# A change to a kernel

A Trainium2 kernel in Tile for eight cores. Each change is traced through the code before it is run; then its result is given, and at the end why.

## The inputs

From the reference program:

~~~python
D_MODEL = 2048
BATCH = 1
SEQ = 256
DEPTH = 2
N_MEM = 256
GRID_W = 64
HEAD_DIM = 128
MIX_WIDTH = D_MODEL
MEM_HEADS = 4
MEM_WIDTH = MEM_HEADS * HEAD_DIM
TOK_WIDTH = MIX_WIDTH - MEM_WIDTH
CHUNK = 128
A_GROUPS = TOK_WIDTH // HEAD_DIM
A_GROUP_DIM = HEAD_DIM
Q_HEADS = TOK_WIDTH // HEAD_DIM
KV_HEADS = 4
Q_PER_KV = Q_HEADS // KV_HEADS
KV_WIDTH = KV_HEADS * HEAD_DIM
Q_BLOCK = 128
ROPE_THETA = 10000.0
ROPE_PAIRS = HEAD_DIM // 4
D_FF = ((8 * D_MODEL // 3 + 255) // 256) * 256
N_MIXERS = 2
N_A = (DEPTH + 1) // 2
N_B = DEPTH // 2
EPS = 1e-6
kernel_name = "hybrid_gmlp_axial_gqa_memory_encoder"
_drawn_inputs = setup_float32
def setup_float32(seed: int = 0) -> dict:
    key = jax.random.key(0)
    ks = jax.random.split(key, 20)
    f32 = jnp.float32
    def nrm(k, shape, fan_in):
        return jax.random.normal(k, shape, f32) * (fan_in ** -0.5)
    def gain(k, shape):
        return 1.0 + 0.02 * jax.random.normal(k, shape, f32)
    return {
        "x": jax.random.normal(ks[0], (BATCH, SEQ, D_MODEL), f32),
        "mem": jax.random.normal(ks[1], (BATCH, N_MEM, D_MODEL), f32),
        "g_mix": gain(ks[2], (DEPTH, D_MODEL)),
        "g_ffn": gain(ks[3], (DEPTH, D_MODEL)),
        "w_in_a": nrm(ks[4], (N_A, D_MODEL, 2 * TOK_WIDTH + MEM_WIDTH), D_MODEL),
        "g_v_a": gain(ks[5], (N_A, TOK_WIDTH)),
        "w_spatial": nrm(ks[6], (N_A, A_GROUPS, CHUNK, CHUNK), CHUNK),
        "b_spatial": 0.02 * jax.random.normal(ks[7], (N_A, A_GROUPS, CHUNK), f32),
        "w_in_b": nrm(ks[8], (N_B, D_MODEL, TOK_WIDTH + 2 * KV_WIDTH + MEM_WIDTH), D_MODEL),
        "g_q_b": gain(ks[9], (N_B, HEAD_DIM)),
        "g_k_b": gain(ks[10], (N_B, HEAD_DIM)),
        "g_mem": gain(ks[11], (DEPTH, D_MODEL)),
        "w_mem_kv": nrm(ks[12], (DEPTH, D_MODEL, 2 * MEM_WIDTH), D_MODEL),
        "g_mq": gain(ks[13], (DEPTH, HEAD_DIM)),
        "g_mk": gain(ks[14], (DEPTH, HEAD_DIM)),
        "w_out": nrm(ks[15], (DEPTH, MIX_WIDTH, D_MODEL), MIX_WIDTH),
        "w_gate_up": nrm(ks[16], (DEPTH, D_MODEL, 2 * D_FF), D_MODEL),
        "w_down": nrm(ks[17], (DEPTH, D_FF, D_MODEL), D_FF),
    }
def setup_float32(seed=0):
    import zlib
    import numpy as np
    out = dict(_drawn_inputs(seed))
    spreads = {}
    factors = {'g_mix': 3.162,
     'g_ffn': 3.025,
     'g_v_a': 4.681,
     'b_spatial': 4.845,
     'g_q_b': 8.0,
     'g_k_b': 8.0,
     'g_mem': 8.0,
     'g_mq': 8.0,
     'g_mk': 8.0}
    for name, (base, spread) in spreads.items():
        noise = np.random.default_rng([zlib.crc32(name.encode()), seed]).standard_normal(out[name].shape)
        drawn = base * np.exp(spread * noise) if base else spread * noise
        out[name] = __import__('jax').numpy.asarray(drawn.astype(out[name].dtype))
    for name, factor in factors.items():
        out[name] = (out[name] * factor).astype(out[name].dtype)
    return out
def setup_inputs():
    return {k: jnp.asarray(v).astype(jnp.bfloat16) for k, v in setup_float32(0).items()}
~~~

## The kernel

This version passes the check below. Parts that the changes do not touch are left out, as marked.

~~~python
import numpy as np
import concourse.bass as bass
from concourse import mybir
from concourse.masks import make_identity
AX = ("core_a", "core_b", "hbm")
GROUPS = [list(range(8))]
BF = mybir.dt.bfloat16
F32 = mybir.dt.float32
H = mybir.dt.float16
AF = mybir.ActivationFunctionType
ALU = mybir.AluOpType
EPS = 1e-6
PACE_US = 2.4
DEP = mybir.DependencyInfo(mybir.DependencyClass.Sync, mybir.DependencyReason.DATA)
D = 2048
FF = 5632
FL = FF // 8
CH = ((0, 384), (384, 320))
FT = ((0, 128), (128, 128), (256, 128), (384, 112), (496, 112), (608, 96))
def input_shard_spec():
    return {
        "x": (None, None, AX),
        "mem": (None, None, AX),
        "g_mix": (None, AX),
        "g_ffn": (None, AX),
        "w_out": (None, None, AX),
        "w_down": (None, None, AX),
        "w_mem_kv": (None, AX, None),
        "g_mem": (None, AX),
    }
def rope_tables():
    t = np.arange(256)
    freqs = 10000.0 ** (-np.arange(32, dtype=np.float32) / 32)
    ar = (t // 64).astype(np.float32)[:, None] * freqs
    ac = (t % 64).astype(np.float32)[:, None] * freqs
    ang = np.concatenate([ar, ac], axis=-1)
    tab = np.stack([np.cos(ang), np.sin(ang)], axis=1)
    return tab.astype(np.float32)
def kernel(tc, ins, outs):
    nc = tc.nc
    out = outs[0]
    ve, se, te, gp = nc.vector, nc.scalar, nc.tensor, nc.gpsimd
# ... lines 43 to 59 left out
    ):
        def mm(name="mm"):
            return mmp.tile([128, 512], F32, name=name, tag="mm")
        def tr(cols=512, dt=H):
            return trp.tile([128, cols], dt, name="tr", tag="tr")
        paced = []
        held = []
        def hold(ins):
            held.append(ins)
        def wload(out, in_, us=None):
# ... lines 70 to 77 left out
            for (_, e, prev) in reversed(paced):
                if e <= start - PACE_US:
                    tc.add_manual_dep(d.ins, prev.ins.name, DEP, reason="pace")
                    break
            while held:
                tc.add_manual_dep(d.ins, held.pop().ins.name, DEP, reason="hold")
            paced.append((start, start + us, d))
            return d
        x_own = ap.tile([128, 2, 256], BF, name="x_own", tag="red", bufs=2)
        nc.sync.dma_start(out=x_own[:], in_=ins["x"][0].rearrange("(h p) c -> p h c", p=128))
        rows_a = cp.tile([4, 128], BF, name="rows_a")
        nc.scalar.dma_start(out=rows_a[:], in_=ins["g_mix"].rearrange("l (k p) -> (l k) p", p=128))
        m_own = ap.tile([128, 2, 256], BF, name="m_own", tag="red", bufs=2)
        nc.sync.dma_start(out=m_own[:], in_=ins["mem"][0].rearrange("(h p) c -> p h c", p=128))
        act_warm = cp.tile([128, 1], F32, name="act_warm")
        ve.memset(act_warm[:], 0.0)
        def warm(func):
            se.activation(out=act_warm[:], in_=act_warm[:], func=func)
        warm(AF.Gelu)
        rows_f = cp.tile([4, 128], BF, name="rows_f")
        nc.scalar.dma_start(out=rows_f[:], in_=ins["g_ffn"].rearrange("l (k p) -> (l k) p", p=128))
        rows_m = cp.tile([4, 128], BF, name="rows_m")
        nc.scalar.dma_start(out=rows_m[:], in_=ins["g_mem"].rearrange("l (k p) -> (l k) p", p=128))
        rows_q = cp.tile([4, 128], BF, name="rows_q")
        nc.scalar.dma_start(out=rows_q[0:2, :], in_=ins["g_mq"][:, :])
        nc.scalar.dma_start(out=rows_q[2:4, :], in_=ins["g_mk"][:, :])
        def kview(w):
            return w.rearrange("(k p) c -> p k c", p=128)
        wa = kview(ins["w_in_a"][0])
        w_in_a = wp.tile([128, 16, 640], BF, name="w_in_a", tag="w_in", bufs=1)
        def load_in_a(k0, k1):
            for (o, n, off) in ((0, 256, pid * 192), (256, 256, pid * 192 + 1536), (512, 128, j * 128 + 3072)):
                d = wload(w_in_a[:, k0:k1, o:o + n], wa[:, k0:k1, bass.ds(off, n)])
            return d
        def load_in_b(t, n0, n1):
            wb = kview(ins["w_in_b"][0])
            qs, mq, kk, vv = ((0, 384, j * 384), (384, 128, j * 128 + 2560), (512, 128, j * 128 + 1536), (640, 128, j * 128 + 2048))
            pieces = [(p, k) for k in range(4) for p in (kk, vv)]
            pieces += [(qs, 0), (mq, 0), (mq, 1), (qs, 1), (qs, 2), (qs, 3), (mq, 2), (mq, 3)]
            for (o, n, off), k in pieces[n0:n1]:
                wload(t[:, 4 * k:4 * k + 4, o:o + n], wb[:, 4 * k:4 * k + 4, bass.ds(off, n)])
        def load_kv(l):
            t = wp.tile([128, 2, 1024], BF, name=f"w_kv{l}", tag="w_kv", bufs=1)
            for i in range(2):
                wload(t[:, i, :], ins["w_mem_kv"][l][128 * i:128 * i + 128, :])
            return t
        w_kv = [load_kv(0), None]
        def load_wout(l):
            t = wp.tile([128, 16, 256], BF, name=f"w_out{l}", tag="w_out", bufs=1)
            v = t[:].rearrange("p (r s) c -> p r s c", s=2)
            w = ins["w_out"][l]
            if l == 0:
                tok = w[0:1536, :].rearrange("(r s) c -> s r c", s=192)
                for r in (0, 4):
                    wload(v[:, r:r + 4, 0, :], tok[0:128, r:r + 4])
                wload(v[0:64, :, 1, :], tok[128:192])
                wload(t[64:128].rearrange("p (r s) c -> p r s c", s=2)[:, :, 1, :], w[1536:2048, :].rearrange("(r p) c -> p r c", p=64))
            else:
                v4 = t[:].rearrange("p (j g) c -> p j g c", g=4)
                tok = w[0:1536, :].rearrange("(j g p) c -> p j g c", g=3, p=128)
                for i in range(4):
                    wload(v4[:, i, 0:3, :], tok[:, i])
                wload(v4[:, :, 3, :], w[1536:2048, :].rearrange("(j p) c -> p j c", p=128))
                return t
            return t
        def load_gu(l, ci, gi, kh, ks=(0, 4)):
            src = kview(ins["w_gate_up"][l])
            o, n = CH[ci]
            t = gu[l].get((ci, kh, gi)) or wp.tile([128, 8, 384], BF, name=f"gu{l}_{ci}{gi}{kh}", tag="gu", bufs=7)
            for k in ks:
                wload(t[:, k:k + 4, 0:n], src[:, 8 * kh + k:8 * kh + k + 4, bass.ds(pid * FL + (gi * FF + o), n)])
            gu[l][ci, kh, gi] = t
        GU = [(ci, gi, kh) for ci in range(2) for gi in range(2) for kh in range(2)]
        def load_wd(l):
            src = ins["w_down"][l].rearrange("(r f) c -> f r c", f=FL)
            ts = []
            for i, (o, n) in enumerate(FT):
                t = wp.tile([128, 8, 256], BF, name=f"wd{l}_{i}", tag="wd", bufs=6)
                for r in (0, 4):
                    wload(t[0:n, r:r + 4, :], src[o:o + n, r:r + 4, :])
                ts.append(t)
            return ts
        ident = cp.tile([128, 128], BF, name="ident")
        make_identity(nc, ident[:])
        ident_h = cp.tile([128, 128], H, name="ident_h")
        ve.tensor_copy(out=ident_h[:], in_=ident[:])
        ident_f = cp.tile([128, 128], F32, name="ident_f")
        ve.tensor_copy(out=ident_f[:], in_=ident[:])
        ones = cp.tile([128, 1], BF, name="ones")
        ve.memset(ones[:], 1.0)
        neghalf = cp.tile([128, 8], F32, name="neghalf")
        ve.memset(neghalf[:], -0.5)
        ones8 = cp.tile([128, 8], F32, name="ones8")
        ve.memset(ones8[:], 1.0)
        eps_t = cp.tile([128, 1], F32, name="eps_t")
        ve.memset(eps_t[:], EPS)
        wk = cp.tile([128, 512], BF, name="wk")
        gp.memset(wk[:], 0.5)
        def keep(n):
            p = mm()
            for _ in range(n):
                te.matmul(p[:], lhsT=ident[:], rhs=wk[:], start=True, stop=True)
        def power(o, s, w):
            gp.tensor_tensor(out=o, in0=s, in1=neghalf[:, 0:w], op=ALU.pow)
        def sum8(o, in_, n):
            jk = ap.tile([128, 8], F32, name="jk8", bufs=2)
            ve.tensor_tensor_reduce(out=jk[:], in0=in_, in1=ones8[:], scale=1.0 / n, scalar=EPS, op0=ALU.mult, op1=ALU.add,
                                    accum_out=o)
        evx0 = ap.tile([128, 2, 8, 129], F32, name="evx0")
        evx = [[evx0[:, h] for h in range(2)], [ap.tile([128, 8, 129], F32, name=f"evx1{h}") for h in range(2)]]
        evm = [ap.tile([128, 8, 128], F32, name=f"evm{h}") for h in range(2)]
        eva = [[ap.tile([128, 8, 384], H, name=f"eva{h}{ci}") for ci in range(2)] for h in range(2)]
        evmix = [e[0][:].rearrange("p r f -> p (r f)")[:, 0:2048].rearrange("p (r f) -> p r f", r=8) for e in eva]
        xsel = eva[0][1][:].rearrange("p r f -> p (r f)")[:, 0:2048]
        aT = [[ap.tile([FT[3 * ci][1], 384], H, name=f"aT{h}{ci}") for ci in range(2)] for h in range(2)]
        for h in range(2):
            gp.memset(aT[h][1][96:112, 256:384], 0.0)
        evrv = [ap.tile([128, 8, 1], F32, name=f"evrv{h}") for h in range(2)]
        xT = ap.tile([128, 2, 256], F32, name="xT")
        shared = [t[:] for t in (evx0, *evx[1], *evm, *evrv, *eva[0], *eva[1])]
        with tc.collective(replica_groups=GROUPS, shared_outs=shared, sems=29) as cc:
            nsem = [0]
            def bcast(dst, src, kind="repeat"):
                sem = cc.sems[nsem[0]]
                nsem[0] += 1
                pat = "R p f -> S p R f" if kind == "repeat" else "R p S f -> S p R f"
                inc = cc.remote_dma_broadcast_einops(dst[:], src[:], remote_sem=sem, **{kind: pat})
                cc.wait_inc(sem, inc, acquire=[dst[:]])
            def stats(ev, name, col=128):
                r = ap.tile([128, 1], F32, name=name, bufs=2)
                sum8(r[:], ev[:, :, col], D)
                power(r[:], r[:], 1)
                r2 = ap.tile([128, 1], F32, name=name + "s", bufs=2)
                ve.tensor_scalar(out=r2[:], in0=r[:], scalar1=128.0 ** -0.5, scalar2=None, op0=ALU.mult)
                return r, r2
            def xtile(ev, kt):
                R, i = divmod(kt, 2)
                return ev[:, R, 64 * i:64 * i + 64].bitcast(H)
            def payload():
                t = ap.tile([128, 129], F32, name="pay", bufs=4)
                return t, t[:].bitcast(H)
            def own_stats(own, h, pay_t):
                junk = ap.tile([128, 256], BF, name="junk", bufs=2)
                se.activation(out=junk[:], in_=own[:, h, :], func=AF.Square, accum_out=pay_t[:, 128:129])
            load_in_a(0, 2)
            gT = cp.tile([128, 8], F32, name="gT")
# ... lines 224 to 247 left out
            gM = cp.tile([128, 4], F32, name="gM")
# ... lines 249 to 251 left out
            mgT = ap.tile([128, 2, 2, 256], H, name="mgT")
# ... lines 253 to 255 left out
            mss = ap.tile([128, 2], F32, name="mss")
            for h in range(2):
                junk = ap.tile([128, 256], BF, name="junk", bufs=2)
# ... lines 259 to 261 left out
            def mem_kv(l, h, between=None):
                pk = ap.tile([128, 8, 128], F32, name="pk", tag="pd", bufs=2)
# ... lines 264 to 271 left out
                if l == 0:
                    c = gp.tensor_copy(out=pk[:, :, 96], in_=mss[:, h:h + 1].to_broadcast([128, 8]))
                    if h == 0:
                        tc.add_manual_dep(c.ins, gate.ins.name, DEP, reason="the weights first")
# ... lines 276 to 289 left out
            def mem_send(l, h, pk):
                n = 128 if l else 97
                bcast(evm[h][:, :, 0:n], pk[:, :, 0:n], "rearrange")
# ... lines 293 to 297 left out
            gcomb = cp.tile([128, 2], F32, name="gcomb")
# ... lines 299 to 301 left out
            gqk_m = cp.tile([128, 4], F32, name="gqk_m")
            ve.tensor_copy(out=gqk_m[:], in_=p[:, 0:4])
            ve.tensor_copy(out=gT[:, 4:8], in_=p[:, 4:8])
            ve.tensor_tensor(out=gcomb[:], in0=gqk_m[:, 0:2], in1=gqk_m[:, 2:4], op=ALU.mult)
            rx = [stats(evx[0][h], f"rx{h}") for h in range(2)]
            load_in_a(8, 12)
            load_in_a(12, 14)
# ... lines 309 to 311 left out
            wsp = cp.tile([128, 3, 128], BF, name="wsp")
# ... lines 313 to 315 left out
            brow = cp.tile([2, 128], BF, name="brow")
            nc.sync.dma_start(out=brow[:], in_=ins["b_spatial"][0][bass.ds(g0, 2), :])
            rows_v = cp.tile([1, 192], BF, name="rows_v")
            nc.sync.dma_start(out=rows_v[:], in_=ins["g_v_a"][0][bass.ds(pid * 192, 192)].rearrange("(o f) -> o f", o=1))
            ind_d = nc.inline_tensor(np.repeat(np.eye(2, dtype=np.float32), 128, axis=1), name="ind2")
            ind_f = cp.tile([2, 192], F32, name="ind_f")
# ... lines 322 to 325 left out
            rt = ap.tile([128, 2, 2, 2, 32], F32, name="rt", tag="yt")
            rows_b = cp.tile([1, 2, 128], BF, name="rows_b")
            nc.sync.dma_start(out=rows_b[:, 0, :], in_=ins["g_q_b"][:, :])
            nc.sync.dma_start(out=rows_b[:, 1, :], in_=ins["g_k_b"][:, :])
            gqk = cp.tile([128, 2, 128], BF, name="gqk")
            rtab = cp.tile([128, 3, 2, 2, 128], H, name="rtab")
# ... lines 332 to 336 left out
            row1 = cp.tile([1, 128], BF, name="row1")
            ve.memset(row1[:], 1.0)
            def send_x(h, jt, state, gcol, ev, src):
                if jt == 0:
                    state["pay"] = payload()
                    state["sq"] = ap.tile([128, 2, 128], BF, name="sq", bufs=2)
                pay_t, pay = state["pay"]
                xs = xT[:, jt, 128 * h:128 * h + 128]
                ve.tensor_tensor(out=xs, in0=xs, in1=src, op=ALU.add)
                se.activation(out=state["sq"][:, jt, :], in_=xs, func=AF.Square)
                last = ve.tensor_scalar(out=pay[:, 128 * jt:128 * jt + 128], in0=xs,
                                        scalar1=gT[:, gcol + jt:gcol + jt + 1], scalar2=None, op0=ALU.mult)
                def fin():
                    p = tr(2, F32)
                    for i in range(2):
                        te.matmul(p[:, 0:1], lhsT=state["sq"][:, i, :], rhs=ones[:], start=(i == 0), stop=(i == 1))
                    c = se.activation(out=pay_t[:, 128:129], in_=p[:, 0:1], func=AF.Copy)
                    bcast(ev, pay_t)
                    return c
                return last, fin
            rmem = []
            def mem_sum(l, h, p):
                nc_ = 128 if l else 96
                for R in range(8):
                    te.matmul(p[:, 256 * h:256 * h + 2 * nc_], lhsT=ident_h[:], rhs=evm[h][:, R, 0:nc_].bitcast(H),
                              start=(R == 0), stop=(R == 7))
            def mem_take(l, p=None):
                if not rmem:
                    rmem.extend(stats(evm[h], f"rmem{h}", 96) for h in range(2))
                nc_ = 128 if l else 96
                if p is None:
                    p = mm()
                    for h in range(2):
                        mem_sum(l, h, p)
                ss = ap.tile([128, 2], F32, name="kms", bufs=1)
                vm = ap.tile([128, 2, 2 * nc_ - 128], H, name=f"vm{l}")
                junk = ap.tile([128, 256], BF, name="junk", bufs=2)
                for h in range(2):
                    se.activation(out=junk[:, 0:128], in_=p[:, 256 * h:256 * h + 128], func=AF.Square, scale=rmem[h][1][:],
                                  accum_out=ss[:, h:h + 1])
                se.activation(out=ss[:], in_=ss[:], func=AF.Identity, bias=eps_t[:])
                power(ss[:], ss[:], 2)
                for h in range(2):
                    se.activation(out=vm[:, h, :], in_=p[:, 256 * h + 128:256 * h + 2 * nc_], func=AF.Copy, scale=rmem[h][0][:])
                return p, ss, vm
            def mem_keys(l, p, ss):
                kh = ap.tile([128, 2, 128], H, name="kmh", bufs=1)
                for h in range(2):
                    ve.tensor_scalar(out=kh[:, h, :], in0=p[:, 256 * h:256 * h + 128], scalar1=rmem[h][0][:],
                                     scalar2=ss[:, h:h + 1], op0=ALU.mult, op1=ALU.mult)
                return kh
            def mem_keys_t(l, kh):
                kmT = ap.tile([128, 2, 128], H, name="kmT", bufs=2)
                t = tr()
                for h in range(2):
                    te.transpose(t[:, 128 * h:128 * h + 128], kh[:, h, :], ident_h[:])
                ve.tensor_scalar(out=kmT[:].rearrange("p a b -> p (a b)"), in0=t[:, 0:256], scalar1=gcomb[:, l:l + 1],
                                 scalar2=None, op0=ALU.mult)
                return kmT
            def probs(parts, scs, n):
                sm = ap.tile([128, n], F32, name=f"sm{n}", bufs=2)
                nb = ap.tile([128, n], F32, name=f"nb{n}", bufs=2)
                prs = []
                i = 0
                for s, k in parts:
                    ve.tensor_reduce(out=nb[:, i:i + k], in_=s.rearrange("p (a b) -> p a b", a=k),
                                     axis=mybir.AxisListType.X, op=ALU.max)
                    ve.scalar_tensor_tensor(out=nb[:, i:i + k], in0=nb[:, i:i + k], scalar=-1.0, in1=scs[:, i:i + k],
                                            op0=ALU.mult, op1=ALU.mult)
                    for q in range(k):
                        pr = ap.tile([128, 256], H, name="pr", bufs=4)
                        se.activation(out=pr[:], in_=s[:, 256 * q:256 * q + 256], func=AF.Exp, scale=scs[:, i:i + 1],
                                      bias=nb[:, i:i + 1], accum_out=sm[:, i:i + 1])
                        prs.append(pr)
                        i += 1
                return prs, sm
            def norm_diag(sm, i):
                dg = ap.tile([128, 128], H, name="dg", bufs=4)
                ve.tensor_scalar(out=dg[:], in0=ident_h[:], scalar1=sm[:, i:i + 1], scalar2=None, op0=ALU.mult)
                return dg
            def out_proj(l, h, gcol, other=None, oat=12):
                state = {}
                for jt in range(2):
                    p = mm()
                    for kt in range(16):
                        R, i = divmod(kt, 2)
                        if other and (jt, kt) == (0, oat):
                            other()
                        te.matmul(p[:, 0:128], lhsT=w_out[l][:, kt, 128 * jt:128 * jt + 128],
                                  rhs=evmix[h][:, R, 128 * i:128 * i + 128], start=(kt == 0), stop=(kt == 15))
                    last = send_x(h, jt, state, gcol, evx[1][h], p[:, 0:128])
                return last
            def gate_up(l, ci, h, ev, r, between=None):
                n = CH[ci][1]
                ps = [mm(), mm()]
                for gi in range(2):
                    if gi and between:
                        between()
                    for kt in range(16):
                        te.matmul(ps[gi][:, 0:n], lhsT=xtile(ev, kt), rhs=gu[l][ci, kt // 8, gi][:, kt % 8, 0:n],
                                  start=(kt == 0), stop=(kt == 15))
                s = ap.tile([128, 384], H, name="s", tag="pd", bufs=2)
                a = ap.tile([128, 384], H, name="a", bufs=2)
                se.activation(out=s[:, 0:n], in_=ps[0][:, 0:n], func=AF.Silu, scale=r[0][:])
                ve.scalar_tensor_tensor(out=a[:, 0:n], in0=ps[1][:, 0:n], scalar=r[0][:], in1=s[:, 0:n], op0=ALU.mult, op1=ALU.mult)
                def send():
                    p = tr()
                    for i in range(3):
                        o, w = FT[3 * ci + i]
                        te.transpose(p[0:w, 128 * i:128 * i + 128], a[:, o - CH[ci][0]:o - CH[ci][0] + w], ident_h[:])
                    if ci == 0:
                        ve.tensor_copy(out=aT[h][0][:], in_=p[:, 0:384])
                    else:
                        ve.tensor_copy(out=aT[h][1][0:112, 0:256], in_=p[0:112, 0:256])
                        se.activation(out=aT[h][1][0:96, 256:384], in_=p[0:96, 256:384], func=AF.Copy)
                    bcast(eva[h][ci][0:FT[3 * ci][1]], aT[h][ci])
                return send
            def ftiles(ci):
                for i in range(3):
                    for R in range(8):
                        yield i, R, FT[3 * ci + i][1]
            def down_x(l, h, jt, ci, p, other=None):
                for n, (i, R, kk) in enumerate(ftiles(ci)):
                    if other and n == 10:
                        other()
                    te.matmul(p[:, 0:128], lhsT=wd[l][3 * ci + i][0:kk, R, 128 * jt:128 * jt + 128],
                              rhs=eva[h][ci][0:kk, R, 128 * i:128 * i + 128], start=(ci == 0 and n == 0), stop=(ci == 1 and n == 23))
            def down_tok(l, h, c0, c1, ci, p, other=None):
                for n, (i, R, kk) in enumerate(ftiles(ci)):
                    if other and n == 11:
                        other()
                    te.matmul(p[:, 0:c1 - c0], lhsT=eva[h][ci][0:kk, R, 128 * i:128 * i + 128],
                              rhs=wd[l][3 * ci + i][0:kk, R, c0:c1], start=(ci == 0 and n == 0), stop=(ci == 1 and n == 23))
            def ffn_up(l, ev, r, mid):
                pend = None
                for ci in range(2):
                    for h in range(2):
                        pend = gate_up(l, ci, h, ev[h], r[h], pend)
                        if (ci, h) == (0, 1):
                            mid()
                return pend
            zp, zq = [mm(), mm()], [mm(), mm()]
            def z0(k0, k1):
                for kt in range(k0, k1):
                    for h in range(2):
                        te.matmul(zp[h][:, 0:384].rearrange("p (a b) -> p a b", a=2), lhsT=xtile(evx[0][h], kt),
                                  rhs=w_in_a[:, kt, 0:512].rearrange("p (a b) -> p a b", a=2)[:, :, 0:192],
                                  start=(kt == 0), stop=(kt == 15))
                        te.matmul(zq[h][:, 0:128], lhsT=xtile(evx[0][h], kt), rhs=w_in_a[:, kt, 512:640],
                                  start=(kt == 0), stop=(kt == 15))
            z0(0, 4)
            keep(8)
            z0(4, 12)
            kpv = mem_take(0)
            kh = mem_keys(0, *kpv[:2])
            vm = kpv[2]
            z0(12, 15)
            wspT = cp.tile([128, 3, 128], BF, name="wspT")
# ... lines 495 to 498 left out
            ind = cp.tile([2, 192], BF, name="ind")
            ve.tensor_copy(out=ind[:], in_=ind_f[:])
            z0(15, 16)
            kmT = mem_keys_t(0, kh)
            ub, vg = [], []
            qb = ap.tile([128, 2, 128], H, name="qb")
            ssq = ap.tile([128, 2], F32, name="ssq")
            for h in range(2):
                v = ap.tile([128, 192], H, name="vb", bufs=2)
                se.activation(out=v[:], in_=zp[h][:, 192:384], func=AF.Gelu, scale=rx[h][0][:])
                sv = ap.tile([128, 1], F32, name="sv", bufs=2)
                junk = ap.tile([128, 256], BF, name="junk", bufs=2)
                se.activation(out=junk[:, 0:192], in_=v[:], func=AF.Square, accum_out=sv[:])
                bcast(evrv[h], sv)
                vg.append(v)
            for h in range(2):
                u = ap.tile([128, 192], H, name="ub", bufs=2)
                se.activation(out=u[:], in_=zp[h][:, 0:192], func=AF.Gelu, scale=rx[h][0][:])
                ub.append(u)
            warm(AF.Exp)
            keep(4)
            t = tr()
            for h in range(2):
                ve.tensor_scalar(out=qb[:, h, :], in0=zq[h][:, 0:128], scalar1=rx[h][1][:], scalar2=None, op0=ALU.mult)
                te.transpose(t[:, 128 * h:128 * h + 128], qb[:, h, :], ident_h[:])
            qT0 = ap.tile([128, 2, 128], H, name="qT0")
            ve.tensor_copy(out=qT0[:].rearrange("p a b -> p (a b)"), in_=t[:, 0:256])
            junk = ap.tile([128, 128], BF, name="junkv", bufs=1)
            for h in range(2):
                ve.tensor_tensor_reduce(out=junk[:], in0=qb[:, h, :], in1=qb[:, h, :], scale=1.0, scalar=EPS,
                                        op0=ALU.mult, op1=ALU.add, accum_out=ssq[:, h:h + 1])
            power(ssq[:], ssq[:], 2)
            s = mm()
            for h in range(2):
                te.matmul(s[:, 256 * h:256 * h + 256], lhsT=qT0[:, h, :], rhs=kmT[:].rearrange("p a b -> p (a b)"),
                          start=True, stop=True)
            tus = []
# ... lines 536 to 545 left out
            for h in range(2):
                t = ap.tile([128, 192], F32, name="vg", tag="red", bufs=2)
# ... lines 548 to 550 left out
            for h in range(2):
                t = tus[h]
                u = ap.tile([128, 256], H, name="uT", bufs=2)
# ... lines 554 to 556 left out
            mp = [ap.tile([128, 256], H, name="mp", bufs=2) for h in range(2)]
            rvs = []
            for h in range(2):
                rv = ap.tile([128, 1], F32, name="rv", bufs=2)
# ... lines 561 to 572 left out
            for h in range(2):
                vn = ap.tile([128, 192], H, name="vn", bufs=2)
                ve.tensor_scalar(out=vn[:], in0=vg[h][:], scalar1=rvs[h][:], scalar2=None, op0=ALU.mult)
                vns.append(vn)
            pT = ap.tile([128, 4, 128], H, name="pT2")
            se.activation(out=pT[:].rearrange("p a b -> p (a b)"), in_=pTp[:], func=AF.Copy)
            for h in range(2):
                p = mm()
                for b in range(3):
                    lo, co = (64, 0) if b == 1 else (0, 64 * b)
                    o = p[lo:lo + 64, co:co + 128]
                    te.matmul(o, lhsT=ind[:, 64 * b:64 * b + 64], rhs=brow[:], start=True, stop=False)
                    te.matmul(o, lhsT=vns[h][:, 64 * b:64 * b + 64], rhs=wspT[:, b, :], start=False, stop=True)
                pm = mm()
                for kc in range(2):
                    te.matmul(pm[64:128, 0:128], lhsT=vm[:, kc, :], rhs=pT[:, 2 * h + kc, :], start=(kc == 0), stop=(kc == 1))
                ve.tensor_tensor(out=mp[h][:, 0:128], in0=p[:, 0:128], in1=uT[h][:, 0:128], op=ALU.mult)
                ve.tensor_tensor(out=mp[h][0:64, 128:256], in0=p[0:64, 128:256], in1=uT[h][0:64, 128:256], op=ALU.mult)
                last = se.activation(out=mp[h][64:128, 128:256], in_=pm[64:128, 0:128], func=AF.Copy)
                bcast(evmix[h], mp[h])
            hold(last)
# ... lines 594 to 606 left out
            w_in_b = wp.tile([128, 16, 768], BF, name="w_in_b", tag="w_in", bufs=1)
            load_in_b(w_in_b, 0, 8)
            pk1.append(mem_kv(1, 1, fin))
            r1 = [stats(evx[1][h], f"rx{h}") for h in range(2)]
            for h in range(2):
                mem_send(1, h, pk1[h])
            half = bass.ds(vpar, 1)
            def mid0():
                p = mm()
                te.matmul(p[:, 0:256], lhsT=row1[:], rhs=rows_b[:].rearrange("o a d -> o (a d)"), start=True, stop=True)
                ve.tensor_copy(out=gqk[:].rearrange("p a d -> p (a d)"), in_=p[:, 0:256])
                rto = ap.tile([128, 1, 2, 2, 32], F32, name="rto")
                ve.tensor_copy(out=rto[:], in_=rt[:, half])
                for h, i in ((0, 0), (1, 0), (2, 0), (2, 1)):
                    rs = rto[:, 0] if h == 2 else rt[:, h]
                    g4 = gqk[:, 0 if h == 2 else 1, :].rearrange("p (b s f) -> p b s f", b=2, s=2)
                    c4 = rtab[:, h, 0, i, :].rearrange("p (b s f) -> p b s f", b=2, s=2)
                    s4 = rtab[:, h, 1, i, :].rearrange("p (b s f) -> p b s f", b=2, s=2)
                    for s_ in range(2):
                        ve.tensor_tensor(out=c4[:, :, s_, :], in0=rs[:, 0], in1=g4[:, :, s_, :], op=ALU.mult)
                    ve.scalar_tensor_tensor(out=s4[:, :, 0, :], in0=rs[:, 1], scalar=-1.0, in1=g4[:, :, 1, :],
                                            op0=ALU.mult, op1=ALU.mult)
                    ve.tensor_tensor(out=s4[:, :, 1, :], in0=rs[:, 1], in1=g4[:, :, 0, :], op=ALU.mult)
            send = ffn_up(0, evx[1], r1, mid0)
            pa = [mm(), mm()]
            down_x(0, 0, 0, 0, pa[0])
            send()
            warm(AF.Exp)
            st = {}
            down_x(0, 0, 1, 0, pa[1])
            down_x(0, 0, 0, 1, pa[0])
            send_x(0, 0, st, 2, evx[0][0], pa[0][:, 0:128])
            down_x(0, 0, 1, 1, pa[1])
            _, fin = send_x(0, 1, st, 2, evx[0][0], pa[1][:, 0:128])
            st = {}
            for jt in range(2):
                p = mm()
                down_x(0, 1, jt, 0, p, fin if jt == 0 else None)
                down_x(0, 1, jt, 1, p)
                last, finB = send_x(1, jt, st, 2, evx[0][1], p[:, 0:128])
                hold(last)
                load_in_b(w_in_b, 8 + 3 * jt, 11 + 5 * jt)
            kT = ap.tile([128, 2, 128], H, name="kT")
            vt = ap.tile([128, 2, 128], H, name="vt")
            def z_kv(h, others={}):
                p = mm()
                for kt in range(16):
                    if kt in others:
                        others[kt]()
                    te.matmul(p[:, 0:256], lhsT=xtile(evx[0][h], kt), rhs=w_in_b[:, kt, 512:768], start=(kt == 0), stop=(kt == 15))
                return p
            def z_q(q, others={}):
                p = mm()
                for kt in range(16):
                    if kt in others:
                        others[kt]()
                    te.matmul(p[:, 0:256], lhsT=xsel[:, 128 * kt:128 * kt + 128], rhs=w_in_b[:, kt, 256 * q:256 * q + 256],
                              start=(kt == 0), stop=(kt == 15))
                return p
            rx2 = ap.tile([128, 2, 2], F32, name="rx2")
            def stats1(h):
                sum8(rx2[:, h, 0:1], evx0[:, h, :, 128], D)
                power(rx2[:, h, 0:1], rx2[:, h, 0:1], 1)
                ve.tensor_scalar(out=rx2[:, h, 1:2], in0=rx2[:, h, 0:1], scalar1=128.0 ** -0.5, scalar2=None, op0=ALU.mult)
            def rope(h, y, n, out):
                yt = ap.tile([128, 2, 128 * n], H, name=f"yt{n}", bufs=3 - n)
                yr, t2 = yt[:, 0], yt[:, 1]
                ve.tensor_tensor(out=yr, in0=y, in1=rtab[:, h, 0, 0:n, :].rearrange("p a b -> p (a b)"), op=ALU.mult)
                y4 = y.rearrange("p (b s f) -> p b s f", s=2, f=32)
                t4 = t2.rearrange("p (b s f) -> p b s f", s=2, f=32)
                s4 = rtab[:, h, 1, 0:n, :].rearrange("p i (b s f) -> p (i b) s f", s=2, f=32)
                for s_ in range(2):
                    ve.tensor_tensor(out=t4[:, :, s_, :], in0=y4[:, :, 1 - s_, :], in1=s4[:, :, s_, :], op=ALU.mult)
                ve.tensor_tensor(out=out, in0=yr, in1=t2, op=ALU.add)
            def elem_k(h, p):
                r, r2 = rx2[:, h, 0:1], rx2[:, h, 1:2]
                sk = ap.tile([128, 1], F32, name="ssk", bufs=2)
                junk = ap.tile([128, 256], BF, name="junk", bufs=2)
                se.activation(out=junk[:, 0:128], in_=p[:, 0:128], func=AF.Square, scale=r2, accum_out=sk[:])
                se.activation(out=sk[:], in_=sk[:], func=AF.Identity, bias=eps_t[:])
                power(sk[:], sk[:], 1)
                kk = ap.tile([128, 128], H, name="kk", bufs=2)
                rope(h, p[:, 0:128], 1, kk[:])
                se.activation(out=vt[:, h, :], in_=p[:, 128:256], func=AF.Copy, scale=r)
                ve.tensor_scalar(out=kk[:], in0=kk[:], scalar1=r, scalar2=sk[:], op0=ALU.mult, op1=ALU.mult)
                return kk
            def trans_k(h, kk):
                t = tr()
                te.transpose(t[:, 0:128], kk[:], ident_h[:])
                ve.tensor_copy(out=kT[:, h, :], in_=t[:, 0:128])
            def raw_q(p, dve):
                qr = ap.tile([128, 256], H, name="qr", bufs=2)
                if dve:
                    ve.tensor_copy(out=qr[:], in_=p[:, 0:256])
                else:
                    se.activation(out=qr[:], in_=p[:, 0:256], func=AF.Copy)
                return qr
            def rope_q(q, qr):
                qk = ap.tile([128, 256], H, name="qk", bufs=2)
                n = 2 - q
                rope(2, qr[:, 0:128 * n], n, qk[:, 0:128 * n])
                return [qk[:, 0:128], (qk, qr)[q][:, 128:256]]
            def squares(qr, ss, c):
                junk = ap.tile([128, 256], BF, name="junk", bufs=2)
                se.activation(out=junk[:, 0:128], in_=qr[:, 128 * c:128 * c + 128], func=AF.Square, scale=rsel[:, 0, 1:2],
                              accum_out=ss[:, c:c + 1])
            def ssq_tile():
                return ap.tile([128, 2], F32, name="ssq2", bufs=2)
            def rms(ss):
                se.activation(out=ss[:], in_=ss[:], func=AF.Identity, bias=eps_t[:])
                power(ss[:], ss[:], 2)
            def trans_q(qk, dve):
                t = tr()
                for i in range(2):
                    te.transpose(t[:, 128 * i:128 * i + 128], qk[i], ident_h[:])
                qT = ap.tile([128, 2, 128], H, name="qT", bufs=2)
                o = qT[:].rearrange("p a b -> p (a b)")
                if dve:
                    ve.tensor_copy(out=o, in_=t[:, 0:256])
                else:
                    se.activation(out=o, in_=t[:, 0:256], func=AF.Copy)
                return qT
            def scores(q, qT):
                ss = [mm(), mm()]
                for i in range(2):
                    keys = late["kmT"] if (q, i) == (1, 1) else kT
                    te.matmul(ss[i][:, 0:256], lhsT=qT[:, i, :], rhs=keys[:].rearrange("p a b -> p (a b)"),
                              start=True, stop=True)
                return ss
            def max_(s, i):
                nb = ap.tile([128, 1], F32, name=f"nb_{i}", bufs=2)
                ve.tensor_reduce(out=nb[:], in_=s[i][:, 0:256], axis=mybir.AxisListType.X, op=ALU.max)
                return nb
            def bias_(nb, i, sc):
                ve.scalar_tensor_tensor(out=nb[:], in0=nb[:], scalar=-1.0, in1=sc[:, i:i + 1], op0=ALU.mult, op1=ALU.mult)
                return nb
            def exp_(s, i, sc, nb):
                sm = ap.tile([128, 1], F32, name=f"sm_{i}", bufs=2)
                pr = ap.tile([128, 256], H, name="pr", bufs=4)
                se.activation(out=pr[:], in_=s[i][:, 0:256], func=AF.Exp, scale=sc[:, i:i + 1],
                              bias=nb[:], accum_out=sm[:])
                return pr, sm
            def scales(ss):
                sc = ap.tile([128, 2], F32, name="sc2", bufs=2)
                ve.tensor_scalar(out=sc[:], in0=ss[:], scalar1=rsel[:, 0, 1:2], scalar2=None, op0=ALU.mult)
                return sc
            def recips(es):
                for _, sm in es:
                    ve.reciprocal(out=sm[:], in_=sm[:])
                return [norm_diag(sm, 0) for _, sm in es]
            def norm_t(pr, dg):
                pa = tr(256, F32)
                for kc in range(2):
                    te.matmul(pa[:, 128 * kc:128 * kc + 128], lhsT=pr[:, 128 * kc:128 * kc + 128], rhs=dg[:],
                              start=True, stop=True)
                return pa
            def copy_t(pa, dve):
                pT = ap.tile([128, 256], H, name="pT4", bufs=3)
                if dve:
                    ve.tensor_copy(out=pT[:], in_=pa[:])
                else:
                    se.activation(out=pT[:], in_=pa[:], func=AF.Copy)
                return pT
            def values(p, i, v, pT):
                for kc in range(2):
                    te.matmul(p[:, 128 * i:128 * i + 128], lhsT=v[:, kc, :], rhs=pT[:, 128 * kc:128 * kc + 128],
                              start=(kc == 0), stop=(kc == 1))
            stats1(0)
            pk0 = z_kv(0, {6: finB})
            pm1 = mm()
            mem_sum(1, 0, pm1)
            w_out[1] = load_wout(1)
            load_gu(1, *GU[0])
            load_gu(1, *GU[1], ks=(0,))
            k0 = elem_k(0, pk0)
            sum8(rx2[:, 1, 0:1], evx0[:, 1, :, 128], D)
            power(rx2[:, 1, 0:1], rx2[:, 1, 0:1], 1)
            ve.tensor_copy(out=xsel.bitcast(F32).rearrange("p (o r f) -> p o r f", o=1, r=8), in_=evx0[:, half, :, 0:128])
            ve.tensor_scalar(out=rx2[:, 1, 1:2], in0=rx2[:, 1, 0:1], scalar1=128.0 ** -0.5, scalar2=None, op0=ALU.mult)
            def mid_k0():
                trans_k(0, k0)
            pk1 = z_kv(1, {12: mid_k0})
            mem_sum(1, 1, pm1)
            k1 = elem_k(1, pk1)
            rsel = ap.tile([128, 1, 2], F32, name="rsel")
            ve.tensor_copy(out=rsel[:], in_=rx2[:, half, :])
            rr = ap.tile([128, 1], F32, name="rr")
            ve.tensor_tensor(out=rr[:], in0=rsel[:, 0, 1:2], in1=rsel[:, 0, 1:2], op=ALU.mult)
            kp1, ks1, vm1 = mem_take(1, pm1)
            late = {}
            def mid_k():
                trans_k(1, k1)
            def mid_m():
                late["kmT"] = mem_keys_t(1, kh1)
            pq0 = z_q(0, {6: mid_k})
            qr0 = raw_q(pq0, False)
            qk0 = rope_q(0, qr0)
            ss0 = ssq_tile()
            for c in range(2):
                squares(qr0, ss0, c)
            rms(ss0)
            kh1 = mem_keys(1, kp1, ks1)
            def mid_q():
                late["qT"] = trans_q(qk0, False)
            def mid_s():
                late["s"] = scores(0, late["qT"])
            pq1 = z_q(1, {7: mid_q, 12: mid_s})
            s0 = late["s"]
            nb0 = [max_(s0, 0)]
            sc0 = scales(ss0)
            bias_(nb0[0], 0, sc0)
            qr1 = raw_q(pq1, True)
            mid_m()
            nb0.append(max_(s0, 1))
            bias_(nb0[1], 1, sc0)
            e0 = [exp_(s0, 0, sc0, nb0[0])]
            ss1 = ssq_tile()
            squares(qr1, ss1, 0)
            e0.append(exp_(s0, 1, sc0, nb0[1]))
            squares(qr1, ss1, 1)
            rms(ss1)
            qk1 = rope_q(1, qr1)
# ... lines 829 to 839 left out
            keep(3)
            p0 = mm()
            for i in range(2):
                values(p0, i, vt, pT0[i])
            keep(2)
            e1 = [exp_(s1, 0, sc1, nb1[0])]
            mp0 = ap.tile([128, 256], H, name="mp", bufs=2)
# ... lines 847 to 852 left out
            keep(2)
            p1 = mm()
            for i in range(2):
                values(p1, i, (vt, vm1)[i], pT1[i])
            mp1 = ap.tile([128, 256], H, name="mp", bufs=2)
            last = se.activation(out=mp1[:], in_=p1[:, 0:256], func=AF.Copy)
            bcast(evmix[1], mp1)
            warm(AF.Silu)
# ... lines 861 to 863 left out
            wo = w_out[1][:].rearrange("p (j g) c -> p j g c", g=4)
            po = [[mm() for jt in range(2)] for h in range(2)]
            def proj(q, h, jt):
                for n in range(8):
                    j4, e = divmod(n, 2)
                    te.matmul(po[h][jt][:, 0:128], lhsT=wo[:, j4, 2 * q + e, 128 * jt:128 * jt + 128],
                              rhs=evmix[q][:, 2 * j4 + h, 128 * e:128 * e + 128], start=(q == 0 and n == 0), stop=(q == 1 and n == 7))
# ... lines 871 to 875 left out
            for h in range(2):
                st = {}
                for jt in range(2):
                    proj(1, h, jt)
                    if h and not jt:
                        fin()
                    last, fin_ = send_x(h, jt, st, 6, evx[1][h], po[h][jt][:, 0:128])
                fin = fin_
                hold(last)
# ... lines 885 to 891 left out
            keep(4)
            r3 = [stats(evx[1][h], f"rx{h}") for h in range(2)]
            xtok = ap.tile([128, 2, 256], F32, name="xtok", tag="yt")
            def mid1():
                for h in range(2):
                    p = tr(256, F32)
                    for jt in range(2):
                        te.transpose(p[:, 128 * jt:128 * jt + 128], xT[:, jt, 128 * h:128 * h + 128], ident_f[:])
                    ve.tensor_copy(out=xtok[:, h, :], in_=p[:])
            def finish(h, p, c0, c1):
                n = (c1 - c0) // 2
                fo = ap.tile([128, n], F32, name=f"fo{n}", tag="mp", bufs=2)
                ve.tensor_tensor(out=fo[:].bitcast(BF), in0=p[:, 0:c1 - c0], in1=xtok[:, h, c0:c1], op=ALU.add)
                bcast(evx[0][h][:, :, c0 // 2:c1 // 2], fo)
            def store(h):
                evf = evx[0][h][:, :, 0:128].bitcast(BF)
                nc.sync.dma_start(out=out[0, 128 * h:128 * h + 128, :].rearrange("p (r f) -> p r f", r=8), in_=evf)
            send = ffn_up(1, evx[1], r3, mid1)
            p = mm()
            down_tok(1, 0, 0, 256, 0, p, send)
            down_tok(1, 0, 0, 256, 1, p)
            finish(0, p, 0, 256)
            store(0)
            ps = [mm(), mm()]
            for ci in range(2):
                for jt in range(2):
                    down_tok(1, 1, 128 * jt, 128 * jt + 128, ci, ps[jt])
                    if ci == 1:
                        finish(1, ps[jt], 128 * jt, 128 * jt + 128)
            store(1)
~~~

## The check

Each version is built for the chip and then run in the instruction-level simulator with its race detector on. The run must end, and the outputs must be finite and agree with the reference within bounds. A version can fail by a data race, a semaphore race, a deadlock, NaN or inf, wrong values, a read of memory that it has not written, or a refusal by the build. The simulator fills memory that was never written with NaN and refuses most reads of bytes that still belong to an earlier tile. Tile gives a tile its slot at its first write; tiles of one tag take their slots in the order in which the code first writes them, while other ready work may be reordered; a deadlock over slots is found when the kernel is built. The race detector takes semaphore waits and drains, with what follows from them, as order. Queue order serves between TensorE's matmuls and transposes, except in the row-tile case below; on another engine it does not order a compute instruction's write after an earlier compute instruction's read, whatever the distance. It also counts as data races, when nothing orders them, two engines on one PSUM bank and 32-partition quadrant, reads included; two matmuls from different row tiles of one tiling mode into one bank and quadrant; and two Pool instructions in which different Q7 cores both read or both write the same 16 partitions, the cores being counted from each operand's start partition. A wait on an engine's compute instruction covers its earlier compute instructions. Most reads of SBUF or PSUM bytes last written under another tensor's name are refused, padding included.

## Change 1, to the kernel above

~~~diff
--- before.py
+++ after.py
@@ -355,19 +355,15 @@
                     return c
                 return last, fin
             rmem = []
-            def mem_sum(l, h, p):
-                nc_ = 128 if l else 96
-                for R in range(8):
-                    te.matmul(p[:, 256 * h:256 * h + 2 * nc_], lhsT=ident_h[:], rhs=evm[h][:, R, 0:nc_].bitcast(H),
-                              start=(R == 0), stop=(R == 7))
-            def mem_take(l, p=None):
+            def mem_take(l):
                 if not rmem:
                     rmem.extend(stats(evm[h], f"rmem{h}", 96) for h in range(2))
-                nc_ = 128 if l else 96
-                if p is None:
-                    p = mm()
-                    for h in range(2):
-                        mem_sum(l, h, p)
+                nc_ = 96
+                p = mm()
+                for h in range(2):
+                    for R in range(8):
+                        te.matmul(p[:, 256 * h:256 * h + 192], lhsT=ident_h[:], rhs=evm[h][:, R, 0:96].bitcast(H),
+                                  start=(R == 0), stop=(R == 7))
                 ss = ap.tile([128, 2], F32, name="kms", bufs=1)
                 vm = ap.tile([128, 2, 2 * nc_ - 128], H, name=f"vm{l}")
                 junk = ap.tile([128, 256], BF, name="junk", bufs=2)
@@ -467,13 +463,13 @@
                         other()
                     te.matmul(p[:, 0:c1 - c0], lhsT=eva[h][ci][0:kk, R, 128 * i:128 * i + 128],
                               rhs=wd[l][3 * ci + i][0:kk, R, c0:c1], start=(ci == 0 and n == 0), stop=(ci == 1 and n == 23))
-            def ffn_up(l, ev, r, mid):
+            def ffn_up(l, ev, r, mids):
                 pend = None
                 for ci in range(2):
                     for h in range(2):
                         pend = gate_up(l, ci, h, ev[h], r[h], pend)
-                        if (ci, h) == (0, 1):
-                            mid()
+                        if (ci, h) in mids:
+                            mids[ci, h]()
                 return pend
             zp, zq = [mm(), mm()], [mm(), mm()]
             def z0(k0, k1):
@@ -627,10 +623,29 @@
                     ve.scalar_tensor_tensor(out=s4[:, :, 0, :], in0=rs[:, 1], scalar=-1.0, in1=g4[:, :, 1, :],
                                             op0=ALU.mult, op1=ALU.mult)
                     ve.tensor_tensor(out=s4[:, :, 1, :], in0=rs[:, 1], in1=g4[:, :, 0, :], op=ALU.mult)
-            send = ffn_up(0, evx[1], r1, mid0)
+            vm1 = ap.tile([128, 2, 128], H, name="vm1")
+            kh1 = ap.tile([128, 2, 128], H, name="kmh1")
+            msum = ap.tile([128, 256], F32, name="msum")
+            def mem_half(h):
+                r = rmem[h][0]
+                e = evm[h][:].bitcast(H)
+                t = ap.tile([128, 4, 256], F32, name="msh", tag="pd", bufs=2)
+                ve.tensor_tensor(out=t[:], in0=e[:, 0:4], in1=e[:, 4:8], op=ALU.add)
+                ve.tensor_tensor(out=t[:, 0:2], in0=t[:, 0:2], in1=t[:, 2:4], op=ALU.add)
+                ve.tensor_tensor(out=msum[:], in0=t[:, 0], in1=t[:, 1], op=ALU.add)
+                r2 = ap.tile([128, 2], F32, name="rm2", bufs=2)
+                ve.tensor_tensor(out=r2[:, 0:1], in0=rmem[h][1][:], in1=rmem[h][1][:], op=ALU.mult)
+                junk = ap.tile([128, 256], BF, name="junk", bufs=2)
+                ve.tensor_tensor_reduce(out=junk[:, 0:128], in0=msum[:, 0:128], in1=msum[:, 0:128], scale=r2[:, 0:1], scalar=EPS,
+                                        op0=ALU.mult, op1=ALU.add, accum_out=r2[:, 1:2])
+                power(r2[:, 1:2], r2[:, 1:2], 1)
+                se.activation(out=vm1[:, h, :], in_=msum[:, 128:256], func=AF.Copy, scale=r[:])
+                ve.tensor_scalar(out=kh1[:, h, :], in0=msum[:, 0:128], scalar1=r[:], scalar2=r2[:, 1:2], op0=ALU.mult, op1=ALU.mult)
+            send = ffn_up(0, evx[1], r1, {(0, 0): mid0, (0, 1): lambda: mem_half(0), (1, 0): lambda: mem_half(1)})
             pa = [mm(), mm()]
             down_x(0, 0, 0, 0, pa[0])
             send()
+            kmT1 = mem_keys_t(1, kh1)
             warm(AF.Exp)
             st = {}
             down_x(0, 0, 1, 0, pa[1])
@@ -729,7 +744,7 @@
             def scores(q, qT):
                 ss = [mm(), mm()]
                 for i in range(2):
-                    keys = late["kmT"] if (q, i) == (1, 1) else kT
+                    keys = kmT1 if (q, i) == (1, 1) else kT
                     te.matmul(ss[i][:, 0:256], lhsT=qT[:, i, :], rhs=keys[:].rearrange("p a b -> p (a b)"),
                               start=True, stop=True)
                 return ss
@@ -773,8 +788,6 @@
                               start=(kc == 0), stop=(kc == 1))
             stats1(0)
             pk0 = z_kv(0, {6: finB})
-            pm1 = mm()
-            mem_sum(1, 0, pm1)
             w_out[1] = load_wout(1)
             load_gu(1, *GU[0])
             load_gu(1, *GU[1], ks=(0,))
@@ -786,18 +799,14 @@
             def mid_k0():
                 trans_k(0, k0)
             pk1 = z_kv(1, {12: mid_k0})
-            mem_sum(1, 1, pm1)
             k1 = elem_k(1, pk1)
             rsel = ap.tile([128, 1, 2], F32, name="rsel")
             ve.tensor_copy(out=rsel[:], in_=rx2[:, half, :])
             rr = ap.tile([128, 1], F32, name="rr")
             ve.tensor_tensor(out=rr[:], in0=rsel[:, 0, 1:2], in1=rsel[:, 0, 1:2], op=ALU.mult)
-            kp1, ks1, vm1 = mem_take(1, pm1)
             late = {}
             def mid_k():
                 trans_k(1, k1)
-            def mid_m():
-                late["kmT"] = mem_keys_t(1, kh1)
             pq0 = z_q(0, {6: mid_k})
             qr0 = raw_q(pq0, False)
             qk0 = rope_q(0, qr0)
@@ -805,7 +814,6 @@
             for c in range(2):
                 squares(qr0, ss0, c)
             rms(ss0)
-            kh1 = mem_keys(1, kp1, ks1)
             def mid_q():
                 late["qT"] = trans_q(qk0, False)
             def mid_s():
@@ -816,7 +824,6 @@
             sc0 = scales(ss0)
             bias_(nb0[0], 0, sc0)
             qr1 = raw_q(pq1, True)
-            mid_m()
             nb0.append(max_(s0, 1))
             bias_(nb0[1], 1, sc0)
             e0 = [exp_(s0, 0, sc0, nb0[0])]
@@ -906,7 +913,7 @@
             def store(h):
                 evf = evx[0][h][:, :, 0:128].bitcast(BF)
                 nc.sync.dma_start(out=out[0, 128 * h:128 * h + 128, :].rearrange("p (r f) -> p r f", r=8), in_=evf)
-            send = ffn_up(1, evx[1], r3, mid1)
+            send = ffn_up(1, evx[1], r3, {(0, 1): mid1})
             p = mm()
             down_tok(1, 0, 0, 256, 0, p, send)
             down_tok(1, 0, 0, 256, 1, p)
~~~

### Trace

1. Hunks in diff order.
- `mem_sum` goes; `mem_take(l)` sums eight R blocks inline with 96 columns into one `mm()`.
- `ffn_up` takes a dict `mids`, keyed by `(ci, h)`.
- New tiles `vm1`, `kmh1`, `msum`; `mem_half(h)` with tile `msh` (tag `pd`, bufs=2), `rm2` and `junk`; `mid0` moves from (0,1) to (0,0).
- `kmT1 = mem_keys_t(1, kh1)` follows `send()`.
- `scores` uses `kmT1`.
- Removed: `pm1`, both `mem_sum(1, ...)`, `mem_take(1, pm1)`, `mid_m`, `mem_keys(1, ...)`.
- The second `ffn_up` gets `{(0, 1): mid1}`.

2. `mem_take(0)`. Old with p=None, l=0: h=0 wrote columns 0:192 and h=1 wrote 256:448, R=0 with start and R=7 with stop. The new loop writes `p[:, 256 * h:256 * h + 192]` from `evm[h][:, R, 0:96].bitcast(H)`: 96 fp32 are 192 fp16. The two groups run one after the other, so h=1's start clears bits only after h=0's eighth matmul has finished its sum. `vm` is 2*96-128 = 64 wide. Identical for layer 0.

3. Do the layer-1 bytes of `evm` exist when `mem_half` reads them? `mem_send(1, h, pk1[h])` sends n=128, into `evm[h][:, :, 0:128]`, with `cc.wait_inc(sem, inc, acquire=[dst[:]])`. Both sends precede `ffn_up(0, ...)` in the code. The read `e = evm[h][:].bitcast(H)` is [128,8,256] under the same name, so Tile sees the acquire as producer. Column 96 held layer-0 statistics, but `rmem` was filled in `mem_take(0)`, before the send. No later write to `evm` is printed.

4. The sum by hand. First add: t[0..3] = e[0..3]+e[4..7], shapes [128,4,256] on all three, fp32 out. Second: t[0,1] += t[2,3], with out equal to in0 exactly; two inputs of one tile at partition 0. Third: `msum` = t[0]+t[1]. Eight blocks, each once. The second `mem_half` rewrites `msum` while ScalarE may still read `msum[:, 128:256]` for `vm1[:, 0]`; this is a WAR between engines on a Tile tile, and Tile adds the semaphore for it.

5. Scaling. Old: Square with scale `rmem[h][1]` gives sum(x²)·r²/128, EPS is added, then pow -0.5. New: r2[:,0] = rmem1², then `tensor_tensor_reduce(... scale=r2[:, 0:1], scalar=EPS ...)` gives EPS + sum(x²·r2). `power(r2[:, 1:2], ...)` is the same pow on Pool, SBUF only. kh1 = msum·r·pow and vm1 = msum·r, as in `mem_keys` and `mem_take`. Both pointer scalars are fp32 and so share one dtype, as the Trainium skill asks of two pointer scalars in one instruction. Values agree.

6. Is `scale=r2[:, 0:1]` legal? Every printed earlier call passes a float (`scale=1.0 / n`, `scale=1.0`). The Trainium skill says that a scalar operand of VectorE is an immediate or a [P, 1] operand, without naming this instruction. No printed line refuses it, and none accepts it. An open risk at build time, not a finding. The dependency on r2 written just before is tracked, and the accumulator goes to the other column.

7. Tag `pd`, two slots. `msh` is 4*256*4 = 4096 bytes, equal to `pk` (8*128*4), so slots do not grow. First writes in order: pk(1,0), pk(1,1), s(0,0), s(0,1), msh0, s(1,0), msh1, s(1,1). s(0,0) needs pk(1,0) sent, as in the old code. msh0 takes s(0,0)'s slot, freed by `a`; s(1,0) takes s(0,1)'s; msh1 waits for the third add of msh0. msh0 waits for the layer-1 broadcast, which every core issues before its own `ffn_up`; no broadcast of that group depends on a later `s`. No cycle.

8. PSUM. `mid0` after (0,0) takes one `mm` between two pairs; its p is freed by the `gqk` copy, needing only `row1` and `rows_b`. It has no data dependency on the gate matmuls. `kmT1` uses one `tr`, after `send()`'s `tr`; it needs kh1 from DVE, with no wait on later PE work. `pm1`, held for a long span, disappears. The move adds no reader of a bank from a second engine that Tile would miss.

9. Removed waits and names. The matmuls from `evm`, Square, Identity and the `kms` second use go; none was the sole guard of a later write, since `evm` is not rewritten. `late` still carries "qT" and "s". `values(p1, i, (vt, vm1)[i], ...)` finds `vm1[:, kc, :]`, both h written in `mem_half`. `kmT` has bufs=2: layer 0, then layer 1. `rt`, read earlier by `mid0`, was written before the loop in code order. Lines 829 to 839 are left out; the diff does not alter them.

10. Space. New bytes per partition: `kmh1` 512, `msum` 1024, `rm2` 2*32; `vm1` replaces the same-named tile. Growth 1600. Is the total near the limit? wp: w_in 24576 + w_kv 4096 + w_out 8192 + gu 43008 + wd 24576 = 104448. Large ap: evx 16512, evm 8192, eva 24576, aT 3072, xT 2048, mgT 2048, pd 8192, red 2048 = 66688. cp about 10900. Smaller printed ap tiles about 28500, and some 56 padded 32-byte tiles about 1800. That is near 212300 before the change, against 208 KiB = 212992 by the Trainium skill's "about 208 KiB usable". Adding 1600 gives about 213900.

11. Can that be closed? The pool lines 43 to 59 are left out, and with them whether some pools are scoped or the DMA scratch has its usual size; unseen tiles may add more. The skill's figure is approximate, and the small-tile count here is an estimate. `gu` at bufs=7 where eight tiles exist per layer suggests a full SBUF. So the total cannot be formed exactly: a serious suspicion of refusal, not a demonstrated one.

12. Second FFN: `{(0, 1): mid1}` keeps `mid1` at its old point. Table use: Copy under Silu sits in every set, so no table issue.

13. Weighing. Values, ordering, slots and names all close; the riskiest new access is the read of `evm` in `mem_half`, closed by `acquire=[dst[:]]` in `bcast`. Two build risks remain: SBUF space (step 10) and the pointer `scale` (step 6). Neither follows from printed lines. The forecast is a pass, with a build refusal as the main alternative.

Verdict before the run: it passes the check (chance of passing: 66 in 100).

### Result

The version was refused by the build.

~~~text
ValueError: Not enough space for pool "a" with 96.0625 kb per partition, max_allocated=0 in MemoryType.SB. There was 95.0625 kb per partition left
Pool allocated at kernel.py:65
~~~

## Trying a fix

Step 10 found it: growth 1600 bytes. Pool "a" needs 96.0625 kb with 95.0625 left, 1024 bytes over. `msum` costs 1024, so the third add can land in `t[:, 0]`; `kmh1` costs 512 and can share the spent `kmh` slot. Together they return 1536.

~~~diff
--- before.py
+++ after.py
@@ -625,6 +625,5 @@
                     ve.tensor_tensor(out=s4[:, :, 1, :], in0=rs[:, 1], in1=g4[:, :, 0, :], op=ALU.mult)
             vm1 = ap.tile([128, 2, 128], H, name="vm1")
-            kh1 = ap.tile([128, 2, 128], H, name="kmh1")
-            msum = ap.tile([128, 256], F32, name="msum")
+            kh1 = ap.tile([128, 2, 128], H, name="kmh", bufs=1)
             def mem_half(h):
                 r = rmem[h][0]
@@ -633,5 +632,6 @@
                 ve.tensor_tensor(out=t[:], in0=e[:, 0:4], in1=e[:, 4:8], op=ALU.add)
                 ve.tensor_tensor(out=t[:, 0:2], in0=t[:, 0:2], in1=t[:, 2:4], op=ALU.add)
-                ve.tensor_tensor(out=msum[:], in0=t[:, 0], in1=t[:, 1], op=ALU.add)
+                msum = t[:, 0]
+                ve.tensor_tensor(out=msum, in0=msum, in1=t[:, 1], op=ALU.add)
                 r2 = ap.tile([128, 2], F32, name="rm2", bufs=2)
                 ve.tensor_tensor(out=r2[:, 0:1], in0=rmem[h][1][:], in1=rmem[h][1][:], op=ALU.mult)
~~~

Pool "a" falls to 94.5625 kb, 0.5 kb below the 95.0625 left. `msh` now keeps its `pd` slot until `vm1` and `kh1` are written, which needs no later `s`, so no slot cycle arises. The `kmh` slot is free after layer 0's transposes. The main remaining risk is the pointer `scale` of `tensor_tensor_reduce`, which the refusal may have hidden; a pass is still more likely. Chance of passing: 77 in 100.

The patched version passed the check.

The run confirms that the sharing closes the space fault and that the build takes the pointer `scale`; the patched version was not run on a chip. It cures the fault and keeps all that the change set out to do. It gives up some freedom: `msh` holds its `pd` slot until `kh1` and `vm1` are written, and layer 1's keys wait for layer 0's `kmh` slot.

## Why change 1 failed

The rule that decides is that a pool's padded tiles must fit in the bytes that the other pools leave. It comes from the refusal itself; the padding of each tile to 32 bytes is a rule of Tile's allocator. Before the change pool "a" took 96768 bytes and had 576 spare, which protected these lines: one more 512-byte tile would still have fitted.

On a chip. The build refuses this version, so no program exists and nothing reaches a chip.

The trace in hindsight. Step 10 had the cause. Step 11 then set it aside because "the total cannot be formed exactly", and step 13 forecast a pass. An overflow of about 900 bytes was treated as smaller than the doubt in the estimate, which was assumed, not bounded.

The printed code narrowed it. The constants add up to 11040 bytes, not "about 10900". With 104448 for `wp` and the approximate 212992, 97504 remain for `ap`, within 160 of the limit in the message. Step 10's own `ap` figure, 66688 + 28500 + 1800 = 96988, leaves 516 spare, less than the growth.

Step 6's open risk was unfounded for the build: the patched version keeps `scale=r2[:, 0:1]` and passes.

To carry over. When a change adds tiles to an SBUF pool, compare the padded growth with the spare bytes, and let an estimated overflow decide the forecast.
